# A change to a kernel

A Trainium2 kernel in raw Bass. Each change is traced through the code before it is run; then its result is given, and at the end why.

## The inputs

From the reference program:

~~~python
D_MODEL = 1024
BATCH = 1
SEQ = 256
DEPTH = 2
CHUNK = 64
NORM_EPS = 1e-6
A_HEAD_DIM = 64
A_WIDTH = D_MODEL // 2
A_HEADS = A_WIDTH // A_HEAD_DIM
A_DECAY_LORA = 64
A_ICLR_LORA = 64
A_VRES_LORA = 32
A_GATE_LORA = 128
A_GN_EPS = 64e-5
B_HEAD_DIM = 128
B_WIDTH = D_MODEL // 2
B_HEADS = B_WIDTH // B_HEAD_DIM
B_CONV = 4
EVEN_IN = 3 * A_WIDTH + 4 * B_WIDTH + 2 * B_HEADS
MIX_WIDTH = A_WIDTH + B_WIDTH
C_HEAD_DIM = 64
C_HEADS = D_MODEL // C_HEAD_DIM
C_WIDTH = C_HEADS * C_HEAD_DIM
C_WINDOW_CHUNKS = 8
C_MAX_REL = 256
D_FF = 4 * D_MODEL
PLE_DIM = 256
N_EVEN = (DEPTH + 1) // 2
N_ODD = DEPTH // 2
GRID_W = 64
CTX_LEN = 256
HEAD_DIM = 64
Q_BLOCK = 128
ROPE_THETA = 10000.0
EPS = 1e-6
MIX_HALF = D_MODEL // 2
NA_HEADS = MIX_HALF // HEAD_DIM
NA_WIN_R = 8
NA_WIN_C = 16
DA_VDIM = 2 * HEAD_DIM
DA_HEADS = MIX_HALF // DA_VDIM
GQA_Q_HEADS = MIX_HALF // HEAD_DIM
GQA_KV_HEADS = GQA_Q_HEADS // 4
HY_WIDTH = MIX_HALF
HY_EMB_DIM = 33
HY_FILTER_ORDER = 64
def setup_inputs(seed=0):
    out = dict(first_inputs(seed))
    for name, value in second_inputs(seed + 1).items():
        if name != "x":
            out[name + "_2"] = value
    return out
def setup_inputs(seed=0):
    import zlib
    import numpy as np
    out = dict(_drawn_inputs(seed))
    spreads = {}
    factors = {'rwkv_w1': 5.432,
     'rwkv_w2': 5.354,
     'rwkv_k_k': 3.618,
     'rwkv_ln_g': 2.963,
     'rwkv_ln_b': 6.437,
     'gdn_norm_g': 2.847,
     'attn_q_g': 8.0,
     'attn_k_g': 8.0,
     'ffn_conv_b_2': 8.0,
     'na_q_gain_2': 8.0,
     'na_k_gain_2': 8.0,
     'na_rpb_2': 200.0,
     'da_q_gain_2': 8.0,
     'da_k_gain_2': 8.0,
     'da_lambda_q1_2': 8.0,
     'da_lambda_k1_2': 6.979,
     'da_lambda_q2_2': 8.0,
     'da_lambda_k2_2': 8.0,
     'da_subln_gain_2': 6.721,
     'gqa_q_gain_2': 8.0,
     'gqa_k_gain_2': 8.0,
     'hy_conv_b_2': 5.446,
     'hy_freq_2': 8.0}
    for name, (base, spread) in spreads.items():
        noise = np.random.default_rng([zlib.crc32(name.encode()), seed]).standard_normal(out[name].shape)
        drawn = base * np.exp(spread * noise) if base else spread * noise
        out[name] = jnp.asarray(drawn.astype(out[name].dtype))
    for name, factor in factors.items():
        out[name] = (out[name] * factor).astype(out[name].dtype)
    return out
~~~

## The kernel

This version passes the check below. Parts that the changes do not touch are left out, as marked.

~~~python
from contextlib import ExitStack
import math
import numpy as np
import concourse.bass as bass
from concourse import mybir
ACT = mybir.ActivationFunctionType
ALU = mybir.AluOpType
AX = mybir.AxisListType
F32 = mybir.dt.float32
P = 128
D = 1024
KT = D // P
SEQ = 256
CH = 64
RING = 3
# ... lines 16 to 75 left out
    tt = np.arange(n)[:, None].astype(np.float64)
# ... lines 77 to 113 left out
    at, out = 0, {}
# ... lines 115 to 124 left out
    at, out = 0, {}
# ... lines 126 to 130 left out
CPLAN, NCOL = column_plan()
# ... lines 132 to 143 left out
    def one(self):
        self.n += self.by
        return self.by
    def wait_ge(self, sem, n):
        key = str(sem)
        if n > self.seen.get(key, 0):
            self.eng.wait_ge(sem, n)
            self.seen[key] = n
    def mark(self, *names):
        for name in names:
            self.marks[name] = (self.done, self.n)
def build(nc, T, out, counts):
    with ExitStack() as ctx:
        def sb(name, shape):
            return ctx.enter_context(nc.sbuf_tensor(name, shape, F32))
        def sem(name):
            return ctx.enter_context(nc.semaphore(name))
        tensor_done, scalar_done, vector_done = sem("tensor_done"), sem("scalar_done"), sem("vector_done")
# ... lines 162 to 172 left out
        X = sb("X", [P, 4, D])
        HT = sb("HT", [P, KT, 512])
# ... lines 175 to 181 left out
        ADR = sb("ADR", [P, 512])[:, :]
# ... lines 183 to 188 left out
        def C(name, i=0, n=1):
            a, _ = CPLAN[name]
            return CP[:, a + i:a + i + n]
# ... lines 192 to 195 left out
        class Arena:
            def __init__(self, at=0):
                self.at = at
            def take(self, *shape):
                n = int(np.prod(shape))
                v = arena[:, self.at:self.at + n]
                self.at += n
                assert self.at <= AR, (self.at, AR)
                names = "abc"[:len(shape)]
                if len(shape) > 1:
                    v = v.rearrange("p (" + " ".join(names) + ") -> p " + " ".join(names),
                                    **{names[i]: shape[i] for i in range(1, len(shape))})
                return v
        SM = small
# ... lines 210 to 216 stand in the diff
                return 0
            return marks[name][1]
        state = {"bank": 0, "last": [None] * 8, "w": 0}
        pe = Steps(nc.tensor, tensor_done, marks)
        act = Steps(nc.scalar, scalar_done, marks)
        dve = Steps(nc.vector, vector_done, marks)
        def open_bank(name, b=None):
            if b is None:
                b = state["bank"] % 8
                state["bank"] += 1
            if state["last"][b]:
                reader, n = marks.get("read " + state["last"][b], (scalar_done, 0))
                pe.wait_ge(reader, n)
            state["last"][b] = name
            banks[name] = b
            return PS[b]
        def full(e, name):
            e.wait_ge(tensor_done, at(name))
            return PS[banks.get(name, 0)]
        def weight(name):
            i = WAT[name]
            assert i == state["w"], (name, i, state["w"])
            pe.wait_ge(slot_loaded[i % RING], 16 * (i // RING + 1))
            state["w"] += 1
            return ring[:, i % RING, :]
        def mm(out_, lhsT, rhs, start, stop):
            return nc.tensor.matmul(out_, lhsT, rhs, start=start, stop=stop, skip_group_check=True)
        def weight_used(ins, name):
            ins.then_inc(tensor_done, pe.one())
            pe.mark("slot of " + name)
        def pe_feature_block(wname, label, tok=SEQ, kt=KT, tiles=4, act_of=None, m0=0, col=None, after=None):
            w = weight(wname)
            w = w[:, 0:kt * tiles * P].rearrange("p (k c) -> p k c", k=kt)
            per = 512 // tok
            act_of = act_of or (lambda k: HT[:, k, 0:tok])
            for m in range(tiles):
# ... lines 253 to 257 left out
                if m == tiles - 1:
# ... lines 259 to 263 left out
        def pe_token_blocks(wnames, kts, label, lhs, tiles=2):
            pss = []
# ... lines 266 to 281 left out
        def pe_seven(label, chunks, lhs, SA, TB, ready):
            pss = {}
            k0 = 0
            for n, (names, kt) in enumerate(chunks):
                hk, end = kt // 2, n == len(chunks) - 1
                w0, w1 = (weight(x)[:, 0:kt * 512].rearrange("p (k c) -> p k c", k=kt) for x in names)
                S, B = SA[n % len(SA)], TB
                pe.wait_ge(vector_done, at(ready(n)))
                left = {1: lambda k: lhs(k0 + k, 0), 2: lambda k: lhs(k0 + hk + k, 0), 3: lambda k: S[:, 3, k, :],
                        4: lambda k: lhs(k0 + hk + k, 1), 5: lambda k: S[:, 0, k, :], 6: lambda k: S[:, 1, k, :], 7: lambda k: S[:, 2, k, :]}
                right = {1: lambda k: w0[:, k, :], 2: lambda k: w0[:, hk + k, :], 3: lambda k: w1[:, hk + k, :],
                         4: lambda k: B[:, 3, k, :], 5: lambda k: B[:, 0, k, :], 6: lambda k: B[:, 1, k, :], 7: lambda k: B[:, 2, k, :]}
                for j in (1, 2, 5, 7, 6, 3, 4) if end else (1, 2, 3, 5, 7, 6, 4):
                    if n == 0:
                        pss[j] = open_bank(f"{label} m{j}")
                    if j in (3, 5, 6, 7):
                        pe.wait_ge(vector_done, at(f"{label} left{n}"))
                    if j > 3:
                        pe.wait_ge(vector_done, at(f"{label} right{n}.{j}"))
# ... lines 301 to 309 left out
        def dve_left_sums(label, n, a, S, bufs=2):
# ... lines 311 to 313 left out
            A11, A12, A21, A22 = a[:, 0:hk, 0:P], a[:, hk:, 0:P], a[:, 0:hk, P:SEQ], a[:, hk:, P:SEQ]
            S1, S2, S3, S4 = (S[:, i, 0:hk, :] for i in range(4))
            dve.wait_ge(vector_done, dve.n)
            tt(S1, A21, A22, ALU.add).then_inc(vector_done, dve.one())
            tt(S3, A11, A21, ALU.subtract).then_inc(vector_done, dve.one())
# ... lines 319 to 323 left out
        def dve_right_sums(label, n, names, kt, TB):
# ... lines 325 to 329 left out
            w0, w1 = (ring[:, WAT[x] % RING, 0:kt * 512].rearrange("p (k c) -> p k c", k=kt) for x in names)
# ... lines 331 to 338 left out
            dve.mark(f"{label} right{n}.6", f"summed {names[1]}")
            dve.wait_ge(vector_done, dve.n)
            tt(T4, T2, B21, ALU.subtract).then_inc(vector_done, dve.one())
            dve.mark(f"{label} right{n}.4", f"summed {names[0]}")
# ... lines 343 to 345 left out
        def dve_seven(label, U, ready):
# ... lines 347 to 373 left out
            dve.mark(f"read {label} m3", ready(0))
            add(X10, X10, full(dve, f"{label} m4")[:, :], ALU.subtract)
            dve.wait_ge(vector_done, dve.n)
            dve.mark(f"read {label} m4", ready(1))
        def pe_seven_rows(label, names, groups, S, T, act_of, n):
            w0, w1 = (weight(x).rearrange("p (k c) -> p k c", k=KT) for x in names)
            hk = KT // 2
            for q, ms in enumerate(groups):
                b = {c: open_bank(f"{label} {c}{q}") for c in "xzwy"}
                c0 = ms[0] * P
# ... lines 384 to 390 stand in the diff
                    if j in (5, 7, 6, 3):
                        pe.wait_ge(vector_done, at(f"{label} sum{q}.{j}"))
                    if j == 2:
                        pe.wait_ge(scalar_done, at(f"{label} m1 out{q}"))
                    if j == 3:
                        pe.wait_ge(scalar_done, at(f"{label} m5 out{q}"))
                    if j == 4:
                        pe.wait_ge(vector_done, at(f"{label} m7 used{q}"))
                    for i, m in enumerate(ms):
                        for k in range(hk):
                            last = mm(b[into[j]][:, i * n:(i + 1) * n], left[j](k, m), right[j](k), j in (1, 5, 7, 6) and i == 0 and k == 0, j in (2, 6, 3, 4) and k == hk - 1)
                    last.then_inc(tensor_done, pe.one())
                    pe.mark(f"{label} p{q}.{j}")
                    if j in (2, 4) and q == len(groups) - 1:
                        pe.mark(f"slot of {names[0 if j == 2 else 1]}")
                for c, j in (("x", 2), ("z", 3), ("w", 4), ("y", 6)):
                    marks[f"{label} {c}{q}"] = marks[f"{label} p{q}.{j}"]
        def dve_row_sums(label, q, names, cols, S, which, prev=None):
            w0, w1 = (ring[:, WAT[x] % RING, :].rearrange("p (k c) -> p k c", k=KT)[:, :, cols] for x in names)
            for x in names:
                dve.wait_ge(slot_loaded[WAT[x] % RING], 16 * (WAT[x] // RING + 1))
# ... lines 412 to 417 stand in the diff
                    if prev:
                        dve.wait_ge(tensor_done, at(f"{prev} p{q}.{j}"))
                    if j in (6, 3):
                        dve.wait_ge(vector_done, dve.n)
                    tt(d, a, b, op).then_inc(vector_done, dve.one())
                    dve.mark(f"{label} sum{q}.{j}")
            if which[-1] == 3:
                dve.mark(*(f"summed {x}" for x in names))
        def dve_token_sums(label, h0, h1, T):
            hk = KT // 2
            B11, B21, B12, B22 = h0[:, 0:hk], h0[:, hk:], h1[:, 0:hk], h1[:, hk:]
            tt(T[0], B12, B11, ALU.subtract).then_inc(vector_done, dve.one())
            tt(T[2], B22, B12, ALU.subtract).then_inc(vector_done, dve.one())
            dve.wait_ge(vector_done, dve.n)
            tt(T[1], B22, T[0], ALU.subtract).then_inc(vector_done, dve.one())
            dve.wait_ge(vector_done, dve.n)
            tt(T[3], B21, T[1], ALU.subtract).then_inc(vector_done, dve.one())
            dve.wait_ge(vector_done, dve.n)
        def act_seven_copy(label, q, j, dst):
            act.wait_ge(tensor_done, at(f"{label} p{q}.{j}"))
            activation(dst, PS[banks.get(f"{label} {'x' if j == 1 else 'z'}{q}", 0)][:, :], ACT.Copy).then_inc(scalar_done, act.one())
            act.mark(f"{label} m{j} out{q}")
        def dve_seven_q(label, q, M5):
            dve.wait_ge(scalar_done, at(f"{label} m5 out{q}"))
            dve.wait_ge(tensor_done, at(f"{label} p{q}.7"))
            tt(M5, M5, PS[banks.get(f"{label} w{q}", 0)][:, :], ALU.add).then_inc(vector_done, dve.one())
            dve.mark(f"{label} m7 used{q}")
        def dve_seven_u(label, q, M1):
            dve.wait_ge(scalar_done, at(f"{label} m1 out{q}"))
            tt(M1, M1, full(dve, f"{label} y{q}")[:, :], ALU.add).then_inc(vector_done, dve.one())
            dve.mark(f"read {label} y{q}")
            dve.wait_ge(vector_done, dve.n)
        def dve_seven_c(label, q, c, dst, U, view):
            tt(dst, view(U), view(full(dve, f"{label} {c}{q}")[:, :]), ALU.add).then_inc(vector_done, dve.one())
            dve.mark(f"read {label} {c}{q}")
        def dve_seven_gated(label, U, E, tiles, gate, ready):
# ... lines 454 to 456 left out
            def place(d, t, h):
                c = slice(h * 512, (h + 1) * 512)
                op(d, d, gate(tiles[t])[:, c], ALU.mult)
                op(X[:, tiles[t], c], X[:, tiles[t], c], d)
            dve.wait_ge(scalar_done, at(f"{label} m1 out"))
            op(E[:, 0, :], U, full(dve, f"{label} m2")[:, :])
# ... lines 463 to 485 left out
        def pe_turn(label, srcs):
            ps = open_bank(label)
            for i, s in enumerate(srcs):
                last = nc.tensor.transpose(ps[:, i * P:(i + 1) * P], s, K("ident"))
            last.then_inc(tensor_done, pe.one())
            pe.mark(label)
        def copy_out(e, label, dst, src=None):
            ps = full(e, label)
            s = ps[:, :] if src is None else src(ps)
            if e is act:
                nc.scalar.activation(dst, s, ACT.Copy).then_inc(e.done, e.one())
# ... lines 497 to 503 left out
        tt = nc.vector.tensor_tensor
        ts = nc.vector.tensor_scalar
        stt = nc.vector.scalar_tensor_tensor
# ... lines 507 to 509 left out
        def act_norm(label, tiles, junk):
            for t in tiles:
                act.wait_ge(vector_done, at(f"{label} x{t}"))
                activation(junk[:, t % 2, :], X[:, t, :], ACT.Square, accum_out=SS[:, t:t + 1]).then_inc(scalar_done, act.one())
                act.wait_ge(scalar_done, act.n)
                activation(RS[:, t:t + 1], SS[:, t:t + 1], ACT.Sqrt, bias=K("eps"), scale=1.0 / D).then_inc(scalar_done, act.one())
                act.mark(f"{label} rms{t}")
        def dve_norm(label, tiles, xn, scale, shift=None, finish=None):
            def turned(t):
                for h in range(2):
                    n = f"{label} turned {t}.{h}"
                    ps = full(dve, n)
                    dst = HT[:, 4 * h:4 * h + 4, t * P:(t + 1) * P]
                    tt(dst, ps[:, :].rearrange("p (k c) -> p k c", k=4), bc(scale(t)[:, 4 * h:4 * h + 4], [P, 4, P]),
                       ALU.mult).then_inc(vector_done, dve.one())
                    dve.mark("read " + n)
                    if shift:
                        dve.wait_ge(vector_done, dve.n)
                        tt(dst, dst, bc(shift(t)[:, 4 * h:4 * h + 4], [P, 4, P]), ALU.add).then_inc(vector_done, dve.one())
                dve.wait_ge(vector_done, dve.n)
                dve.mark(f"{label} ready {t}")
            n = len(tiles)
            for i in range(n + 2):
                if i < n:
                    t = tiles[i]
                    if finish:
                        finish(t)
                    dve.wait_ge(vector_done, dve.n)
                    dve.mark(f"{label} x{t}")
                if 1 <= i <= n:
                    t = tiles[i - 1]
                    dve.wait_ge(scalar_done, at(f"{label} rms{t}"))
                    nc.vector.reciprocal(RS[:, t:t + 1], RS[:, t:t + 1]).then_inc(vector_done, dve.one())
                    dve.wait_ge(vector_done, dve.n)
                    if i >= 3:
                        dve.wait_ge(tensor_done, at(f"{label} turned {tiles[i - 3]}.1"))
                    ts(xn[:, t % 2, :], X[:, t, :], RS[:, t:t + 1], None, ALU.mult).then_inc(vector_done, dve.one())
                    dve.wait_ge(vector_done, dve.n)
                    dve.mark(f"{label} xn {t}")
                if i >= 2:
                    turned(tiles[i - 2])
        def pe_norm(label, tiles, xn):
            for t in tiles:
                pe.wait_ge(vector_done, at(f"{label} xn {t}"))
                for h in range(2):
                    pe_turn(f"{label} turned {t}.{h}", [xn[:, t % 2, (4 * h + i) * P:(4 * h + i + 1) * P] for i in range(4)])
            pe.wait_ge(vector_done, at(f"{label} ready {tiles[-1]}"))
        def pe_turn_all(label, src, tiles, parts=8):
# ... lines 558 to 561 left out
            pe.wait_ge(scalar_done, at(label + " ready"))
        def act_turn_all(label, tiles):
            for t in tiles:
                for h in range(2):
                    n = f"{label} turned {t}.{h}"
                    ps = full(act, n)
                    activation(HT[:, 4 * h:4 * h + 4, t * P:(t + 1) * P], ps[:, :].rearrange("p (k c) -> p k c", k=4), ACT.Copy).then_inc(scalar_done, act.one())
# ... lines 569 to 571 left out
        def dve_head_norm(label, src, sq, gains):
# ... lines 573 to 579 left out
            for a, b, g in gains:
                stt(src[:, a:b], src[:, a:b], g, sq[:, a:b], ALU.mult, ALU.mult).then_inc(vector_done, dve.one())
            dve.wait_ge(vector_done, dve.n)
            dve.mark(label + " normed")
        def pe_head_norm(label, sq, n, which="head_ones"):
            pe.wait_ge(vector_done, at(label + " sq"))
            for i in range(n):
                ps = open_bank(f"{label} ss{i}")
                mm(ps[:, :], K(which), sq[:, i * 512:(i + 1) * 512], True, True).then_inc(tensor_done, pe.one())
                pe.mark(f"{label} ss{i}")
        def act_head_norm(label, sq, n, scale, eps="eps"):
            for i in range(n):
                ps = full(act, f"{label} ss{i}")
                activation(sq[:, i * 512:(i + 1) * 512], ps[:, :], ACT.Sqrt, bias=K(eps), scale=scale).then_inc(scalar_done, act.one())
# ... lines 594 to 636 left out
        def act_pairs(label, steps, PB):
            n = len(steps)
            for i in range(n + 3):
                if i < n:
                    u, st = steps[i], pair_stats(i)
                    np_ = len(u["parts"])
                    if i >= 3:
                        act.wait_ge(tensor_done, at(f"{label} turned{i - 3}"))
# ... lines 645 to 665 left out
        def dve_pairs(label, steps, PB, lam=None, sums=None, junk=None):
            n = len(steps)
            for i in range(n + 3):
                if i < n:
                    u, st = steps[i], pair_stats(i)
                    np_ = len(u["parts"])
                    for s in range(2):
                        ps = full(dve, f"{label} s{i}.{s}")
                        if u["added"]:
                            if i >= 3:
                                dve.wait_ge(tensor_done, at(f"{label} turned{i - 3}"))
# ... lines 677 to 686 left out
                if 1 <= i < n + 1:
# ... lines 688 to 693 left out
                    if u["lam"]:
                        stt(st[:, 12:12 + np_], st[:, 4:4 + np_], lam, st[:, 8 + np_:8 + 2 * np_], ALU.mult, ALU.mult).then_inc(vector_done, dve.one())
# ... lines 696 to 700 left out
                    else:
                        for s in range(2):
                            for p, (a, b) in enumerate(u["parts"]):
                                c = 8 + s * np_ + p
                                ts(PB[:, j % 3, s, a:b], PB[:, j % 3, s, a:b], st[:, c:c + 1], None, ALU.mult).then_inc(vector_done, dve.one())
# ... lines 706 to 713 left out
                if i >= 3 and steps[i - 3]["lam"]:
                    u, st = steps[i - 3], pair_stats(i - 3)
                    ps = full(dve, f"{label} o{i - 3}")
                    for p, (o, col) in enumerate(u["out"]):
                        ts(o, ps[:, p * P:(p + 1) * P], st[:, 8 + p:9 + p], None, ALU.mult).then_inc(vector_done, dve.one())
                    dve.mark(f"read {label} o{i - 3}")
                    dve.wait_ge(vector_done, dve.n)
                    for p, (o, col) in enumerate(u["out"]):
                        nc.vector.tensor_tensor_reduce(junk[:, p * P:(p + 1) * P], o, o, 1.0, 0.0, ALU.mult, ALU.add,
                                                       sums[:, col:col + 1]).then_inc(vector_done, dve.one())
        ar = Arena()
# ... lines 725 to 772 left out
        def cv(m):
# ... lines 774 to 784 left out
        def pe_lx(label, k, g, masked, XI):
            lab = f"{label} {k}.{g}"
            pe.wait_ge(vector_done, at(lab + " masked"))
            if k == 1:
                pe.wait_ge(scalar_done, at(f"read {label} first{g}"))
# ... lines 790 to 796 left out
        def pe_xlx(label, k, g, lx, XT):
            lab = f"{label} {k}.{g}"
# ... lines 799 to 823 left out
        def dve_grow(label, k, g, XI, XT):
            lab = f"{label} {k}.{g}"
# ... lines 826 to 857 left out
        def dve_mod(i):
            ps = full(dve, f"mod{i}")
            src = ps[:, 0:P].rearrange("p (m c) -> p m c", m=4)[:, :, 0:24].rearrange("p m (j s) -> p j m s", s=2)
            bias = C(f"bada{i}", 0, 48).rearrange("p (j m) -> p j m", m=4).unsqueeze(3).broadcast_to([P, 12, 4, 2])
# ... lines 862 to 1316 left out
        def dve_chunk_out(c):
            t, r = c // 2, slice(64 * (c % 2), 64 * (c % 2) + 64)
            if c < 3:
                ps = full(dve, f"ds{c}")
                wl = bc(WI[:, :, c * 64 + 63], [P, 4, 64])
                S3 = ST.rearrange("p (g c) -> p g c", g=4)
# ... lines 1323 to 1393 left out
        def dve_mix():
# ... lines 1395 to 1518 left out
            for t in range(2):
                s4 = slice(4 * t, 4 * t + 4)
# ... lines 1521 to 1611 left out
        def act_norm_root(label, inv):
            ps = full(act, f"{label} ss")
            activation(inv, ps[:, :], ACT.Sqrt, bias=K("eps"), scale=1.0 / 64).then_inc(scalar_done, act.one())
# ... lines 1615 to 1627 left out
        def dve_norm_apply(label, places):
            for c in range(4):
                ps = full(dve, f"{label} wide{c}")
                for dst, src, gain in places(c, ps):
                    stt(dst, dst, gain, src, ALU.mult, ALU.mult).then_inc(vector_done, dve.one())
# ... lines 1633 to 1651 left out
        def keep_and_square(label, dst, sq, view=None):
            ps = full(act, label)
            s = ps[:, :] if view is None else view(ps)
            activation(dst, s, ACT.Copy).then_inc(scalar_done, act.one())
            activation(sq, s, ACT.Square).then_inc(scalar_done, act.one())
            act.mark("read " + label)
        def dve_add(label, h, tiles, gate=None):
            for t in tiles:
                ps = full(dve, f"{label}{h}.{t}")
                dst = X[:, t, h * 512:(h + 1) * 512]
                if gate is None:
                    tt(dst, dst, ps[:, :], ALU.add).then_inc(vector_done, dve.one())
                else:
                    tt(junk512, ps[:, :], gate(t)[:, h * 512:(h + 1) * 512], ALU.mult).then_inc(vector_done, dve.one())
                    dve.wait_ge(vector_done, dve.n)
                    tt(dst, dst, junk512, ALU.add).then_inc(vector_done, dve.one())
                    dve.wait_ge(vector_done, dve.n)
                dve.mark(f"read {label}{h}.{t}")
        def pe_start():
            pe.wait_ge(loaded["first"], at("first in"))
        def act_start():
            act.wait_ge(loaded["first"], at("first in"))
            act.wait_ge(vector_done, at("ada zero"))
            activation(SCW[:, :, 22:24], C("c", 0, 16).rearrange("p (k s) -> p k s", s=2), ACT.Silu).then_inc(scalar_done, act.one())
            act.wait_ge(vector_done, at("kept ready"))
        def dve_start():
            dve.wait_ge(loaded["first"], at("first in"))
            nc.vector.memset(SCW, 0.0).then_inc(vector_done, dve.one())
            dve.mark("ada zero")
            for n in ("attn_q", "na_q", "da_q", "gqa_q"):
                ts(C(n), C(n), 0.125, None, ALU.mult).then_inc(vector_done, dve.one())
            ts(C("mu_keep", 0, 12), C("mu_keep", 0, 12), -1.0, 1.0, ALU.mult, ALU.add).then_inc(vector_done, dve.one())
            dve.mark("kept ready")
            ts(C("subln"), C("subln"), 1.0 - (0.8 - 0.6), None, ALU.mult).then_inc(vector_done, dve.one())
        def act_eout():
            for h in range(2):
                for t in range(2):
                    n = f"ymix turned {t}.{h}"
                    ps = full(act, n)
                    activation(HT[:, 4 * h:4 * h + 4, t * P:(t + 1) * P], k4(ps[:, :]), ACT.Copy).then_inc(scalar_done, act.one())
# ... lines 1692 to 1694 left out
        def pe_eout():
            ws, pss = [], []
            for h, (Y, src) in enumerate(((YA, "ya src"), (YB, "yb src"))):
# ... lines 1698 to 1700 left out
                for t in range(2):
                    pe.wait_ge(scalar_done, at(f"read ymix turned {t}.{h}"))
# ... lines 1703 to 1750 left out
        def act_mlp(i):
            act_norm(f"ffn{i}", [0, 1], M["junk"])
            for p in range(4):
                l = f"up{i}.{p}"
                if p:
                    act.wait_ge(vector_done, at(f"up{i}.{p - 1} joined"))
# ... lines 1757 to 1761 left out
            act.wait_ge(vector_done, at(f"up{i}.3 joined"))
# ... lines 1763 to 1768 left out
            for t in range(2):
                activation(M["junk"][:, t, :], M["PP"][:, t, :], ACT.Square, accum_out=SS[:, t:t + 1]).then_inc(scalar_done, act.one())
                act.wait_ge(scalar_done, act.n)
            activation(RS[:, 0:2], SS[:, 0:2], ACT.Sqrt, bias=K("eps"), scale=1.0 / D).then_inc(scalar_done, act.one())
            act.wait_ge(scalar_done, act.n)
            act.mark(f"pproj root{i}")
            for h in range(2):
                for t in range(2):
                    n = f"pgate{i}.{h}.{t}"
                    ps = full(act, n)
                    if h == 1:
                        act.wait_ge(vector_done, at(f"sg used{i}.{t}"))
                    activation(M["sg"][:, t, :], ps[:, :], ACT.Sigmoid).then_inc(scalar_done, act.one())
                    act.wait_ge(scalar_done, act.n)
                    act.mark("read " + n, f"sg{i}.{h}.{t}")
        def dve_mlp(i):
            mixed = "aout" if i else "eout"
# ... lines 1786 to 1789 left out
            for p in range(4):
# ... lines 1791 to 1805 left out
                stt(a[:, :, P:SEQ], a[:, :, P:SEQ], 0.0, a[:, :, P:SEQ], ALU.max, ALU.mult).then_inc(vector_done, dve.one())
                stt(b, b, 0.0, b, ALU.max, ALU.mult).then_inc(vector_done, dve.one())
# ... lines 1808 to 1810 left out
            dve.wait_ge(tensor_done, at(f"up{i} done"))
# ... lines 1812 to 1820 left out
            for t in range(2):
                stt(M["PP"][:, t, :], M["PP"][:, t, :], RS[:, t:t + 1], M["pg"], ALU.mult, ALU.mult).then_inc(vector_done, dve.one())
# ... lines 1823 to 1825 left out
        def dve_embed(i, h, t):
            dve.wait_ge(scalar_done, at(f"sg{i}.{h}.{t}"))
            c = slice(h * 512, (h + 1) * 512)
            tt(M["sg"][:, t, :], M["sg"][:, t, :], M["PP"][:, t, c], ALU.mult).then_inc(vector_done, dve.one())
            dve.wait_ge(vector_done, dve.n)
            tt(X[:, t, c], X[:, t, c], M["sg"][:, t, :], ALU.add).then_inc(vector_done, dve.one())
            if h == 0:
                dve.mark(f"sg used{i}.{t}")
        ar = Arena()
# ... lines 1835 to 1894 left out
        def dve_attn():
            dve_norm("mix1", [0, 1], XN3, lambda t: C("mix1", 0, 8), finish=lambda t: dve_embed(0, 1, t))
            for i, (n, Q) in enumerate((("q3", QB), ("k3", KB))):
                dve_norm_inverse(n, INV3[:, i, :])
                dve_norm_apply(n, lambda c, ps: [(Q.rearrange("p (a b) c -> p b a c", b=4)[:, c], two(ps[:, :]), C("attn_" + n[0]))])
            dve.wait_ge(loaded["rel"], at("rel"))
            dve_pairs("band", band_steps, PB3)
            dve_add("aout", 0, [0, 1])
        ar = Arena()
        GT_ = ar.take(2, 2, D)
        junk512 = ar.take(512)
        base2 = ar.at
        def pe_gate(i, s, j):
            pe.wait_ge(vector_done, at(f"diag{i}.{s}.{j}"))
            for h in range(2):
                ps = open_bank(f"gate{i}.{s}.{j}.{h}")
                mm(ps[:, :], K("ones"), DG[:, 4 * h:4 * h + 4, :], True, True).then_inc(tensor_done, pe.one())
                pe.mark(f"gate{i}.{s}.{j}.{h}")
        def act_gate(i, s, j):
            for h in range(2):
                copy_out(act, f"gate{i}.{s}.{j}.{h}", GT_[:, s, j, h * 512:(h + 1) * 512])
            act.mark(f"gate out{i}.{s}.{j}")
        def dve_gate(i, s, j, before=None):
            m = (2, 5)[j]
            if before:
                dve.wait_ge(tensor_done, at(f"gate{before}.1"))
            tt(DG, rows(K("ident"), 8), bc(MOD[:, i, 8 * m:8 * m + 8, s], [P, 8, P]), ALU.mult).then_inc(vector_done, dve.one())
            dve.wait_ge(vector_done, dve.n)
            dve.mark(f"diag{i}.{s}.{j}")
        def mod_scale(i, w):
            return lambda t: MOD[:, i, 8 * (3 * w + 1):8 * (3 * w + 1) + 8, t // 2]
        def mod_shift(i, w):
            return lambda t: MOD[:, i, 8 * 3 * w:8 * 3 * w + 8, t // 2]
        def gate_row(w):
            return lambda t: GT_[:, t // 2, w, :]
        def ffn_places():
# ... lines 1931 to 2009 stand in the diff
                for n, (names, kt) in enumerate(cdown_chunks(i, s)):
                    dve_left_sums(l, n, FH[:, 8 * n:8 * n + kt, s * SEQ:(s + 1) * SEQ], F["left"], 1)
                    dve_right_sums(l, n, names, kt, F["right"])
                dve_seven_gated(l, junk512, F["E"], [2 * s, 2 * s + 1], gate_row(1), lambda t: f"{l} out{t}")
        ar = Arena(base2)
        RC = ar.take(2, SEQ)
        QN, KN, VN = ar.take(4, 512), ar.take(4, 512), ar.take(4, 512)
        QD5, KD5, VD5 = ar.take(4, 512), ar.take(4, 512), ar.take(4, 512)
# ... lines 2018 to 2027 left out
        PTN = [HT.rearrange("p k c -> p (k c)"), arena[:, SQ5_AT:SQ5_AT + 4096]]
        PTN = [v.rearrange("p (s a c) -> p s a c", s=2, a=4) for v in PTN]
        XN5 = SQ5.rearrange("p a b -> p (a b)").rearrange("p (a b) -> p a b", a=2)
        JK5 = BM.rearrange("p a b c -> p (a b c)")[:, 0:2 * D].rearrange("p (a b) -> p a b", a=2)
# ... lines 2032 to 2034 left out
        for g in range(4):
            pt = PTN[g % 2]
            for c in range(3):
# ... lines 2038 to 2041 left out
                for s in range(2):
                    r = slice(64 * s, 64 * s + 64)
                    if c < 2:
                        u["scores"].append([(0, 512, QN[r, g, c * P:(c + 1) * P], KN[r, g, :])])
                        u["table"][s].append((0, SEQ, BM[:, c, 2 * g + s, :]))
                    else:
                        u["scores"].append([(i * SEQ, (i + 1) * SEQ, QN[r, g, (2 + i) * P:(3 + i) * P], KN[r, g, SEQ:512]) for i in range(2)])
# ... lines 2049 to 2080 left out
        def pe_even():
# ... lines 2082 to 2114 left out
            pe.wait_ge(loaded["bias"], at("bm loaded"))
            pe_pairs("even", even_steps, PB5)
            w = weight("wout0").rearrange("p (k c) -> p k c", k=KT)
            pss = [open_bank(f"wout0.{t}") for t in range(4)]
# ... lines 2119 to 2126 left out
            for t in range(4):
                pe.wait_ge(scalar_done, at(f"read yd turned {t}"))
# ... lines 2129 to 2136 left out
        def act_even():
# ... lines 2138 to 2164 left out
            act.wait_ge(vector_done, at("subln sums"))
            ss = SM[:, 152:168]
            activation(ss, ss, ACT.Sqrt, bias=K("eps"), scale=1.0 / P).then_inc(scalar_done, act.one())
            act.mark("subln root")
            for t in range(4):
                n = f"yd turned {t}"
                ps = full(act, n)
                activation(KN[:, :, t * P:(t + 1) * P], k4(ps[:, :]), ACT.Identity, scale=C("subln")).then_inc(scalar_done, act.one())
                act.mark("read " + n)
        def dve_even():
            dve_norm("mod e", [0, 1, 2, 3], XN5, mod_scale(0, 0), mod_shift(0, 0),
                     finish=lambda t: dve_embed(1, 1, t) if t < 2 else dve.wait_ge(loaded["ctx"], at("ctx in")))
# ... lines 2177 to 2185 left out
            tt(LAMR[:, 0:2], C("lam", 0, 2), C("lam", 2, 2), ALU.mult).then_inc(vector_done, dve.one())
# ... lines 2187 to 2201 left out
            ts(LAMR[:, 4:5], LAMR[:, 4:5], -(0.8 - 0.6), None, ALU.add).then_inc(vector_done, dve.one())
# ... lines 2203 to 2212 left out
            dve.wait_ge(scalar_done, at("gate out0.1.1"))
            dve_add("wout", 0, [0, 1, 2, 3], gate_row(0))
        ar = Arena(base2)
# ... lines 2216 to 2250 left out
        def pe_odd():
# ... lines 2252 to 2311 left out
            pe.wait_ge(vector_done, at("taps ready"))
# ... lines 2313 to 2335 left out
        def act_odd():
# ... lines 2337 to 2343 left out
            act.wait_ge(vector_done, at("ur zero"))
# ... lines 2345 to 2374 left out
        def copy_out2(e, label, dst, m):
            ps = full(e, label)
            nc.scalar.activation(dst, ps[0:m, :], ACT.Copy).then_inc(e.done, e.one())
# ... lines 2378 to 2489 left out
        def _(sp):
            e = Steps(sp, stored, marks)
            first = Steps(sp, loaded["first"], marks, by=16)
# ... lines 2493 to 2505 left out
        def _(pool):
# ... lines 2507 to 2554 left out
        def _(tensor):
# ... lines 2556 to 2562 left out
        def _(scalar):
# ... lines 2564 to 2569 left out
        def _(vector):
# ... lines 2571 to 2582 left out
def lay_out(a):
# ... lines 2584 to 2590 left out
    def cols(prefix, w, at=0):
# ... lines 2592 to 2599 left out
    up = np.zeros((P, 1536), np.float32)
# ... lines 2601 to 2660 left out
    for name, (at, n) in CPLAN.items():
# ... lines 2662 to 2674 left out
def kernel(**inputs):
# ... lines 2676 to 2679 left out
    for _ in range(2):
        nc = bacc.Bacc("TRN2", target_bir_lowering=False, num_devices=1)
        T = {k[3:]: nc.dram_tensor(k, v.shape, F32, kind="ExternalInput").ap() for k, v in arrays.items()}
# ... lines 2683 to 2687 left out
~~~

## The check

Each version is built for the chip and then run in the instruction-level simulator with its race detector on. The run must end, and the outputs must be finite and agree with the reference within bounds. A version can fail by a data race, a semaphore race, a deadlock, NaN or inf, wrong values, a read of memory that it has not written, or a refusal by the build. The simulator fills memory that was never written with NaN and refuses most reads of bytes that still belong to an earlier tile. The race detector takes semaphore waits and drains, with what follows from them, as order. Queue order serves between TensorE's matmuls and transposes, except in the row-tile case below; on another engine it does not order a compute instruction's write after an earlier compute instruction's read, whatever the distance. It also counts as data races, when nothing orders them, two engines on one PSUM bank and 32-partition quadrant, reads included; two matmuls from different row tiles of one tiling mode into one bank and quadrant; and two Pool instructions in which different Q7 cores both read or both write the same 16 partitions, the cores being counted from each operand's start partition. A wait on an engine's compute instruction covers its earlier compute instructions. Most reads of SBUF or PSUM bytes last written under another tensor's name are refused, padding included.

## Change 1, to the kernel above

~~~diff
--- before.py
+++ after.py
@@ -210,7 +210,7 @@
         block = ctx.enter_context(nc.Block())
         PLAN = weight_plan()
         WAT = {name: i for i, (name, _) in enumerate(PLAN)}
-        SUMMED = {name for name, _ in PLAN if name.startswith(("down", "up", "cdown"))}
+        SUMMED = {name for name, _ in PLAN if name.startswith(("down", "up", "cdown")) or name.startswith("cup") and not name.endswith(".0")}
         def at(name):
             if name not in marks:
                 unknown.add(name)
@@ -384,7 +384,8 @@
                 into = {1: "x", 5: "z", 7: "w", 2: "x", 6: "y", 3: "z", 4: "w"}
                 left = {1: lambda k, m: w0[:, k, m * P:m * P + P], 2: lambda k, m: w0[:, hk + k, m * P:m * P + P],
                         4: lambda k, m: w1[:, hk + k, m * P:m * P + P],
-                        **{j: lambda k, m, s=S[q][i]: s[:, k, m * P - c0:m * P - c0 + P] for j, i in ((5, 0), (6, 1), (7, 2), (3, 3))}}
+                        **{j: lambda k, m, s=S[q][i]: s[:, k, m * P - c0:m * P - c0 + P] for j, i in ((5, 0), (6, 1), (3, 3))},
+                        7: lambda k, m, s=S[q][2]: w1[:, k, m * P:m * P + P] if s is None else s[:, k, m * P - c0:m * P - c0 + P]}
                 right = {1: lambda k: act_of(k, 0), 2: lambda k: act_of(hk + k, 0), 3: lambda k: act_of(hk + k, 1),
                          **{j: lambda k, t=T[i]: t[:, k, :] for j, i in ((5, 0), (6, 1), (7, 2), (4, 3))}}
                 for j in (1, 5, 7, 2, 6, 3, 4):
@@ -412,6 +413,7 @@
             hk = KT // 2
             A11, A12, A21, A22 = w0[:, 0:hk], w0[:, hk:], w1[:, 0:hk], w1[:, hk:]
             S1, S2, S3, S4 = S[q]
+            S3 = A21 if S3 is None else S3
             for j, d, a, b, op in ((5, S1, A21, A22, ALU.add), (7, S3, A11, A21, ALU.subtract),
                                    (6, S2, S1, A11, ALU.subtract), (3, S4, A12, S2, ALU.subtract)):
                 if j in which:
@@ -1931,79 +1933,171 @@
             ar = Arena(base2)
             H = ar.take(22, 512)
             d = Arena(ar.at)
-            return {"H": H, "xn": ar.take(2, D), "junk": ar.take(2, D), "raw": ar.take(2, 2, 260), "cv": ar.take(2, 512),
-                    "g": ar.take(2, 512), "right": d.take(4, 4, 512), "left": d.take(4, 4, P), "E": d.take(2, 512)}
+            f = Arena(ar.at)
+            T34 = f.take(2, 1024)
+            S124 = f.take(3, 2048)
+            return {"H": H, "xn": ar.take(2, D), "junk": ar.take(2, D), "right": d.take(4, 4, 512), "left": d.take(4, 4, P), "E": d.take(2, 512),
+                    "T": [GT_[:, 0, 0, :], GT_[:, 1, 0, :], T34[:, 0, :], T34[:, 1, :]], "S": S124, "GV": f.take(8, 258), "cv": f.take(1024)}
         F = ffn_places()
         FH = F["H"]
+        cup_groups = [[(0, 1), (2, 3)], [(0, 1, 2, 3)]]
+        def cup_pair(i, p):
+            return [f"cup{i}.{2 * p + 1}", f"cup{i}.{2 * p + 2}"]
+        def cup_sums(i):
+            if i == 0:
+                v = [[F["S"][:, j, q * 1024:(q + 1) * 1024].rearrange("p (k c) -> p k c", k=4) for j in range(3)] for q in range(2)]
+            else:
+                v = [[F["S"][:, j, :].rearrange("p (k c) -> p k c", k=4) for j in range(3)]]
+            return [[s1, s2, None, s4] for s1, s2, s4 in v]
+        def cup_tokens(i):
+            return [t[:, 0:(1024, 512)[i]].rearrange("p (k c) -> p k c", k=4) for t in F["T"]]
+        def cup_outputs(i, p, q):
+            a, b = 2 * p + 1, 2 * p + 2
+            return (2 * a + q, 2 * b + q) if i == 0 else (2 * a, 2 * a + 1, 2 * b, 2 * b + 1)
+        def cup_raw(i, j):
+            g = F["GV"]
+            return g[:, 4 * j:4 * j + 4, :].rearrange("p (s g) c -> p s g c", s=2) if i == 0 else g[:, 2 * j:2 * j + 2, :].rearrange("p (s g) c -> p s g c", s=1)
+        def cup_block(i, half, t):
+            if i == 0:
+                return F["GV"][:, 4 * half + 2 * t:4 * half + 2 * t + 2, 1:1 + SEQ]
+            return F["GV"][:, 4 * half:4 * half + 4, 1 + t * P:1 + (t + 1) * P]
+        def cup_view(i):
+            n = 2 if i == 0 else 4
+            return lambda ap: ap.rearrange("p (a c) -> p a c", a=n)
+        def cup_cv(i, j):
+            n = 512 if i == 0 else 256
+            return F["cv"][:, j * n:(j + 1) * n].rearrange("p (s c) -> p s c", s=2 - i)
+        def pe_turn_tile(label, t, xn):
+            pe.wait_ge(vector_done, at(f"{label} xn {t}"))
+            for h in range(2):
+                pe_turn(f"{label} turned {t}.{h}", [xn[:, t % 2, (4 * h + i) * P:(4 * h + i + 1) * P] for i in range(4)])
+        def weight_of(norm, label, tiles, xn, name):
+            norm(label, tiles, xn)
+            return weight(name).rearrange("p (k c) -> p k c", k=KT)
+        CM1, CM5 = ADR, junk512
         def cdown_chunks(i, s):
             return [([f"cdown{i}.{s}.{h}.{n}" for h in range(2)], (8, 8, 6)[n]) for n in range(3)]
         def pe_ffn(i, S):
-            tiles = list(range(2 * S))
-            pe_norm(f"cffn{i}", tiles, F["xn"])
-            for n in range(11):
-                w = weight(f"cup{i}.{n}").rearrange("p (k c) -> p k c", k=KT)
-                for j in range(2):
-                    for gv in range(2):
-                        lab = f"{'gv'[gv]}up{i}.{2 * n + j}"
-                        ps = open_bank(lab)
-                        m = 2 * j + gv
-                        for k in range(KT):
-                            last = mm(ps[:, 0:S * SEQ], w[:, k, m * P:(m + 1) * P], HT[:, k, 0:S * SEQ], k == 0, k == KT - 1)
+            w = weight_of(pe_norm, f"cffn{i}", [0, 1], F["xn"], f"cup{i}.0")
+            labs = [f"{'gv'[m % 2]}up{i}.{m // 2}" for m in range(4)]
+            pss = []
+            for s in range(S):
+                for m in range(4):
+                    if s == 0:
+                        pss.append(open_bank(labs[m]))
+                    if S == 2 and s == 0 and m == 2:
+                        for t in (2, 3):
+                            pe_turn_tile(f"cffn{i}", t, F["xn"])
+                    if s == 1 and m == 0:
+                        pe.wait_ge(vector_done, at(f"cffn{i} ready 3"))
+                    for k in range(KT):
+                        last = mm(pss[m][:, s * SEQ:(s + 1) * SEQ], w[:, k, m * P:(m + 1) * P], HT[:, k, s * SEQ:(s + 1) * SEQ], k == 0, k == KT - 1)
+                    if s == S - 1:
                         last.then_inc(tensor_done, pe.one())
-                        pe.mark(lab)
-                pe.mark(f"slot of cup{i}.{n}")
+                        pe.mark(labs[m])
+            pe.mark(f"slot of cup{i}.0")
+            n = S * P
+            for p in range(5):
+                pe_seven_rows(f"cup{i} {p}", cup_pair(i, p), cup_groups[i], cup_sums(i), cup_tokens(i),
+                              lambda k, t: HT[:, k, t * n:(t + 1) * n], n)
+            pe.wait_ge(vector_done, at(f"chidden{i}"))
             for s in range(S):
                 pe_seven(f"cdown{i}.{s}", cdown_chunks(i, s), lambda k, t: FH[:, k, s * SEQ + t * P:s * SEQ + (t + 1) * P], [F["left"]], F["right"],
                          lambda n: f"chidden{i}")
         def act_ffn(i, S):
             act_norm(f"cffn{i}", list(range(2 * S)), F["junk"] if i == 0 else Arena(base2).take(2, D))
-            for m in range(22):
-                b = m % 2
+            def silu(m, j):
+                act.wait_ge(vector_done, at(f"cv{i}.{m}"))
+                c = cup_cv(i, j)
+                activation(c, c, ACT.Silu, bias=C(f"fconv_b{i}", m)).then_inc(scalar_done, act.one())
+                act.mark(f"sg{i}.{m}")
+            act.wait_ge(vector_done, at(f"raw zero{i}"))
+            for m in range(2):
                 ps = full(act, f"gup{i}.{m}")
-                act.wait_ge(vector_done, at(f"raw ready{i}.{m}"))
-                for s in range(S):
-                    activation(F["raw"][:, b, s, 1:1 + SEQ], ps[:, s * SEQ:(s + 1) * SEQ], ACT.Copy).then_inc(scalar_done, act.one())
-                act.wait_ge(scalar_done, act.n)
+                activation(cup_raw(i, m)[:, :, 0, 1:1 + SEQ], ps[:, 0:S * SEQ].rearrange("p (s c) -> p s c", s=S), ACT.Copy).then_inc(scalar_done, act.one())
                 act.mark(f"read gup{i}.{m}", f"raw{i}.{m}")
-                act.wait_ge(vector_done, at(f"cv{i}.{m}"))
-                if m >= 2:
-                    act.wait_ge(vector_done, at(f"h{i}.{m - 2}"))
-                activation(F["g"][:, b, 0:S * SEQ], F["cv"][:, b, 0:S * SEQ], ACT.Silu, bias=C(f"fconv_b{i}", m)).then_inc(scalar_done, act.one())
-                act.wait_ge(scalar_done, act.n)
-                act.mark(f"sg{i}.{m}")
+            for m in range(2):
+                silu(m, m)
+            todo, last = [], 1
+            joined = None
+            for p in range(5):
+                l = f"cup{i} {p}"
+                for q in range(len(cup_groups[i])):
+                    if joined:
+                        act.wait_ge(vector_done, at(joined))
+                    act_seven_copy(l, q, 1, CM1)
+                    for x in todo[:len(todo) // 2]:
+                        silu(*x)
+                    act_seven_copy(l, q, 5, CM5)
+                    for x in todo[len(todo) // 2:]:
+                        silu(*x)
+                    act.wait_ge(vector_done, at(f"h{i}.{last}"))
+                    ps = full(act, f"{l} x{q}")
+                    activation(cup_block(i, 0, 0), cup_view(i)(ps[:, :]), ACT.Copy).then_inc(scalar_done, act.one())
+                    act.mark(f"read {l} x{q}", f"{l} first{q}")
+                    todo = [(m, j) for j, m in enumerate(cup_outputs(i, p, q))]
+                    last = todo[-1][0]
+                    joined = f"{l} joined{q}"
+            for x in todo:
+                silu(*x)
             for s in range(S):
                 act_seven(f"cdown{i}.{s}", junk512)
         def dve_ffn(i, S):
-            tiles = list(range(2 * S))
             mixed = "oout" if i else "wout"
-            dve_norm(f"cffn{i}", tiles, F["xn"], mod_scale(i, 1), mod_shift(i, 1), finish=lambda t: dve_add(mixed, 1, [t], gate_row(0)))
-            nc.vector.memset(F["raw"], 0.0).then_inc(vector_done, dve.one())
-            dve.wait_ge(vector_done, dve.n)
-            dve.mark(f"raw ready{i}.0", f"raw ready{i}.1")
-            def conv(m):
-                b = m % 2
+            for s in range(S):
+                dve_norm(f"cffn{i}", [2 * s, 2 * s + 1], F["xn"], mod_scale(i, 1), mod_shift(i, 1), finish=lambda t: dve_add(mixed, 1, [t], gate_row(0)))
+                if s == 0:
+                    nc.vector.memset(F["GV"], 0.0).then_inc(vector_done, dve.one())
+                    dve.wait_ge(vector_done, dve.n)
+                    dve.mark(f"raw zero{i}")
+            def conv(m, j):
+                c, raw = cup_cv(i, j), cup_raw(i, j)[:, :, 0, :]
+                ts(c, raw[:, :, 0:SEQ], C(f"fconv_w{i}", m), None, ALU.mult).then_inc(vector_done, dve.one())
+                for x in (1, 2):
+                    dve.wait_ge(vector_done, dve.n)
+                    stt(c, raw[:, :, x:x + SEQ], C(f"fconv_w{i}", 22 * x + m), c, ALU.mult, ALU.add).then_inc(vector_done, dve.one())
+                dve.mark(f"cv{i}.{m}")
+            def gate(m, j, v):
+                dve.wait_ge(scalar_done, at(f"sg{i}.{m}"))
+                tt(FH[:, m, 0:S * SEQ].rearrange("p (s c) -> p s c", s=S), cup_cv(i, j), v, ALU.mult).then_inc(vector_done, dve.one())
+                dve.mark(f"h{i}.{m}")
+            def groups():
+                return [(p, q) for p in range(5) for q in range(len(cup_groups[i]))]
+            def sums(g, which):
+                if g < len(groups()):
+                    p, q = groups()[g]
+                    ms = cup_groups[i][q]
+                    dve_row_sums(f"cup{i} {p}", q, cup_pair(i, p), slice(ms[0] * P, ms[-1] * P + P), cup_sums(i), which,
+                                 prev=f"cup{i} {p - 1}" if p else None)
+            n = S * P
+            dve_token_sums(f"cup{i}", HT[:, :, 0:n], HT[:, :, n:2 * n], cup_tokens(i))
+            sums(0, (5, 7))
+            sums(0, (6, 3))
+            for m in range(2):
                 dve.wait_ge(scalar_done, at(f"raw{i}.{m}"))
-                if m >= 2:
-                    dve.wait_ge(scalar_done, at(f"sg{i}.{m - 2}"))
-                c = F["cv"][:, b, 0:S * SEQ].rearrange("p (s c) -> p s c", s=S)
-                raw = F["raw"][:, b, 0:S, :]
-                ts(c, raw[:, :, 0:SEQ], C(f"fconv_w{i}", m), None, ALU.mult).then_inc(vector_done, dve.one())
+                conv(m, m)
+            for m in range(2):
+                ps = full(dve, f"vup{i}.{m}")
+                gate(m, m, ps[:, 0:S * SEQ].rearrange("p (s c) -> p s c", s=S))
+                dve.mark(f"read vup{i}.{m}")
+            for g, (p, q) in enumerate(groups()):
+                l, v = f"cup{i} {p}", cup_view(i)
+                dve_seven_q(l, q, CM5)
+                dve_seven_u(l, q, CM1)
+                dve_seven_c(l, q, "z", cup_block(i, 0, 1), CM1, v)
+                sums(g + 1, (5, 7))
+                dve_seven_c(l, q, "w", cup_block(i, 1, 0), CM1, v)
+                tt(cup_block(i, 1, 1), v(CM1), v(CM5), ALU.add).then_inc(vector_done, dve.one())
+                dve.mark(f"{l} joined{q}")
+                sums(g + 1, (6, 3))
                 dve.wait_ge(vector_done, dve.n)
-                stt(c, raw[:, :, 1:1 + SEQ], C(f"fconv_w{i}", 22 + m), c, ALU.mult, ALU.add).then_inc(vector_done, dve.one())
-                dve.wait_ge(vector_done, dve.n)
-                stt(c, raw[:, :, 2:2 + SEQ], C(f"fconv_w{i}", 44 + m), c, ALU.mult, ALU.add).then_inc(vector_done, dve.one())
-                dve.wait_ge(vector_done, dve.n)
-                dve.mark(f"cv{i}.{m}", f"raw ready{i}.{m + 2}")
-            def gate(m):
-                b = m % 2
-                dve.wait_ge(scalar_done, at(f"sg{i}.{m}"))
-                ps = full(dve, f"vup{i}.{m}")
-                tt(FH[:, m, 0:S * SEQ], F["g"][:, b, 0:S * SEQ], ps[:, 0:S * SEQ], ALU.mult).then_inc(vector_done, dve.one())
-                dve.wait_ge(vector_done, dve.n)
-                dve.mark(f"read vup{i}.{m}", f"h{i}.{m}")
-            for m in range(22):
-                conv(m)
-                gate(m)
+                dve.wait_ge(scalar_done, at(f"{l} first{q}"))
+                ms = list(enumerate(cup_outputs(i, p, q)))
+                for j, m in ms:
+                    conv(m, j)
+                for j, m in ms:
+                    gate(m, j, cup_raw(i, j)[:, :, 1, 1:1 + SEQ])
+            dve.wait_ge(vector_done, dve.n)
             dve.mark(f"chidden{i}")
             for s in range(S):
                 l = f"cdown{i}.{s}"
~~~

### Trace

1. Hunks in order.
- `SUMMED` gains `cup{i}.1` to `cup{i}.10`; `.0` stays out.
- `pe_seven_rows`: product 7 takes `w1[:, k, ...]` from the ring when `S[q][2]` is None.
- `dve_row_sums`: `S3 = A21 if S3 is None else S3`, so A11-A21 is written over A21 in the ring.
- `ffn_places`: `raw`, `g` and the old `cv` go; `T` (two pieces in `GT_`, two in the arena), `S`, `GV`, `cv` come.
- `pe_ffn`, `act_ffn`, `dve_ffn`: block 0 direct, blocks 1 to 10 as five pairs in seven products; banks x, z, w, y; buffers `ADR` and `junk512`.

2. Product 7 and the in-place S3. Order in `dve_row_sums` is 5, 7, 6, 3. S1 = A21+A22 reads A21; then A11-A21 overwrites A21. Does anything later read the original A21? Product 6 uses S1 and A11, product 3 uses A12 and S2. PE's `left` reads w0 low (1), w0 high (2), w1 high (4): none reads w1 low except 7. The value is right. Write after read on one engine: the S1 instruction reads A21 and the next DVE instruction writes A21. The race detector does not let queue order cover a write after an earlier read on DVE. The loop has `if prev: dve.wait_ge(tensor_done, ...)` and `if j in (6, 3): dve.wait_ge(vector_done, dve.n)`. For j = 7 neither is a vector wait.

3. Can another line order j=5's read of A21 before j=7's write? Between them: `tt(d, a, b, op).then_inc(vector_done, dve.one())`, `dve.mark(...)`, then for j=7 only the `prev` wait. For p = 0, `prev` is None, so nothing at all. For p ≥ 1 the wait is for `cup{i} {p-1} p{q}.7`, a matmul of the previous pair, ordered after the previous sums only. Is that a chain through this S1? No: the PE product it names belongs to the previous pair. So S1 (reads w1 low) and S3 (writes w1 low) are adjacent with no wait.

4. Does the left-out region carry one? Lines 412 to 417 stand in the diff, and the loop in the diff context ends at `if j in which:`; the next printed lines follow directly with `if prev:`. The hunk begins at `hk = KT // 2` and ends at `if j in which:`, then `if prev:`. Nothing is hidden. The `tt` alias is `nc.vector.tensor_tensor`, so no wait hides there either.

5. Is the access in-place overlap an exception? S3's own reading of A21 as its second input with the same pattern as the output is one instruction, element by element, harmless. The question is only the previous instruction's read. The Trainium skill's VectorE page describes a DRAIN between ops, but calls it no data-visibility fence; the check says queue order does not order a write after an earlier read "whatever the distance". Compare the nearby passing code: `dve_left_sums` issues S1 then S3, writing separate buffers and only reading inputs, so it needed no wait. In `dve_token_sums`, T[0] and T[2] likewise write fresh buffers. `tt(T4, T2, B21, ...)` has a wait before it. The old S3 was a separate buffer, so the missing wait before j = 7 was harmless there.

6. Group shapes. i=0: group (0,1), n=256: bank piece [0:256], [256:512] for m=0,1; total 512 fp32, one bank. S1 is [P,4,256], 1024 elements; S holds 3×2048, q slices of 1024. w1 columns q*256. i=1: group of four, n=128, 512 columns; S1 [P,4,512] = 2048. T for i=0: [P,4,256] = 1024, `GT_[:, 0, 0, :]` is D = 1024. Sizes agree.

7. T in `GT_[:, s, 0, :]`: this is gate row w=0, used by `gate_row(0)` in `dve_add(mixed, 1, ...)`. `dve_token_sums` follows both norms, and each norm ends in `dve.wait_ge(vector_done, dve.n)` inside `turned`, so these reads are closed. `gate_row(1)` is w=1, untouched. For i=1, S=1, one norm; same closing.

8. HT readiness: the sums read HT after `turned(t)`'s final wait. PE waits `ready 3` before s=1 in i=0; `pe_norm` waits for ready 1. PE turns tiles 2 and 3 with banks from `open_bank`, while `pss` holds four open banks: 4 + 4 turned = 8, no reuse of an open bank.

9. Arena space: H 22×512 = 11264; then T34 2048, S 6144, GV 2064, cv 1024 = 11280 after H. The `d` branch takes 8192+2048+1024 = 11264. Growth is 16 floats over that branch; AR is not printed, so no total. Is there overlap between xn/junk and T34/S? ar takes xn at +0 (2048) and junk at +2048 (2048); T34 coincides with xn, S with junk. GV starts at +8192, clear of xn and junk, so the early memset is safe. `T34` is written after `turned`, whose data followed PE's transposes; closed. S after ACT's squares: DVE waited on `rms`; closed for i=0. For i=1 junk lies at `base2`, over H; gates come later.

10. For the first group nothing earlier holds ADR unless other phases do; `junk512` was used by `dve_add` with waits, and ACT follows `raw zero{i}` and `cv` waits, DVE's gates the `sg` waits. For i=0, tiles 2 and 3 use `junk512` after `raw zero`, but `act_norm` and later `cv0.0` come after the second norm; ordered by `cv`.

11. Ring reuse: `summed cup...` is marked at `which[-1] == 3`, and slots are freed for w1 by product 4, for w0 by product 2. The DMA refill of w1 needs product 7's reading too, issued before 4 on PE; covered. The PE wait for product 7 is `sum{q}.7`; its data is the DVE write. Fine. For i=0, q=1 uses other columns.

12. Conv/gate tail: `dve.wait_ge(vector_done, dve.n)` and the `first` wait order DVE's w, z blocks and ACT's x block before `conv`; `h` waits guard GV before ACT's rewrite. DVE's z write of `cup_block(i, 0, 1)` follows DVE conv reads of the last group: `ts`/`stt` conv reads closed by later `dve.wait_ge(vector_done, dve.n)` in `dve_seven_u`. Closed.

13. Ranking. The unordered pair S1 read / S3 write on `ring` w1 low half, in `sums(0, (5, 7))` of the first `dve_ffn`, is present on every schedule, with no wait from any engine between. It gives right values in order, so the predicted failure is the race report, not a wrong number. Nothing earlier in the changed code was found to break.

Verdict before the run: it fails with a data race (chance of passing: 6 in 100).

### Result

The version passed the check. It also gave the right result on a Trainium2 chip.

## Why change 1 passed

A near version deadlocked:

~~~text
DeadlockException: Deadlock detected!
simulate(): machine quiescent with 11 timeline(s) still parked — deadlock:
  Core 0: PE waits for DVE, DVE waits for ACT, ACT waits for PE.
  Core 0: PE is stuck at I-4709 (EventSemaphore, just before kernel.py:243): vector_done (Sem102) is 975 and must be >= 976. DVE I-9841 (TensorTensor, kernel.py:2059) would add 1, but DVE is stuck at it; 617 more instructions would add to it.
  Core 0: DVE is stuck at I-9841 (TensorTensor, kernel.py:2059): scalar_done (Sem101) is 424 and must be >= 426. ACT I-7658 (Activation, kernel.py:440) would add 1, but ACT is stuck at it; 165 more instructions would add to it.
[cut]
~~~

From that version to this one:

~~~diff
--- before.py
+++ after.py
@@ -2017,5 +2017,7 @@
                 activation(cup_raw(i, m)[:, :, 0, 1:1 + SEQ], ps[:, 0:S * SEQ].rearrange("p (s c) -> p s c", s=S), ACT.Copy).then_inc(scalar_done, act.one())
                 act.mark(f"read gup{i}.{m}", f"raw{i}.{m}")
-            todo = [(0, 0), (1, 1)]
+            for m in range(2):
+                silu(m, m)
+            todo, last = [], 1
             joined = None
             for p in range(5):
@@ -2030,9 +2032,10 @@
                     for x in todo[len(todo) // 2:]:
                         silu(*x)
-                    act.wait_ge(vector_done, at(f"h{i}.{todo[-1][0]}"))
+                    act.wait_ge(vector_done, at(f"h{i}.{last}"))
                     ps = full(act, f"{l} x{q}")
                     activation(cup_block(i, 0, 0), cup_view(i)(ps[:, :]), ACT.Copy).then_inc(scalar_done, act.one())
                     act.mark(f"read {l} x{q}", f"{l} first{q}")
                     todo = [(m, j) for j, m in enumerate(cup_outputs(i, p, q))]
+                    last = todo[-1][0]
                     joined = f"{l} joined{q}"
             for x in todo:
~~~

The tightest place is the bank turnover after block `.0` in the two-stream layer (`i` = 0). Four banks go to gup0, vup0, gup1, vup1, and four to the turns of tiles 2 and 3. That makes eight, so `b = {c: open_bank(...) for c in "xzwy"}` comes back to the first four opened: gup0, vup0, gup1 and the first turn of tile 2 (vup1 is opened after the turns). Bank z needs `read vup0.0`, marked after `gate(0, ...)`, which waits for `sg0.0`.

`for m in range(2): silu(m, m)` now runs before the first `act_seven_copy`. The near version put these in `todo`, after the copy of m1. That copy waits for product 1, which PE issues only once all four banks are open. The message fits: DVE needs `scalar_done` 426 with 424 reached, so the copy and then the first silu are missing; PE lacks the one increment of the stuck TensorTensor, which is that gate: counted from the diff's line numbers, line 2059 is the `tt` in `gate`. The bank cycle follows from the code and the message. `last = 1` keeps the wait for `h{i}.1` now that `todo` starts empty.

The in-place `S3 = A21` has no printed wait after S1's read, yet no race was reported. The stated checker rule would predict one. Likely S3's own read of the same bytes stands as the latest read; no run isolates this. The chip result was right.

The trace in hindsight. Steps 5 and 13 went wrong as a forecast. The missing wait that steps 2 to 4 found is real in the print, but step 13 predicted a race report from it, and the passing run refutes that. Step 5 asked whether the in-place overlap is an exception, but set S3's own read of the bytes it overwrites aside as harmless and applied the write-after-read rule to the previous instruction's read. The printed code shows that overlap (`A11, A21` into A21) but does not settle the detector's behaviour.

Step 8 stopped too early: "4 + 4 turned = 8, no reuse of an open bank". It also miscounted the open banks: the turns come at `m == 2`, when `pss` holds three banks, and vup1 is opened after them. It did not open the next four. They wrap onto gup0, vup0, gup1 and the first turn of tile 2, so PE's first product depends on `read vup0.0`, hence on the first gate and the first silu. `silu(m, m)` before the loop was the line to find. Steps 10 and 12 mention the `sg` and `h` waits but never test that order for a cycle. The trace named no second fault.

To carry over. When a rewritten phase opens a new group of PSUM banks, continue the bank count into that group and follow each old bank's reader across the engines, checking that no engine must first consume the new group's output.
